# A change to a kernel

A Trainium2 kernel in raw Bass. Each change is traced through the code before it is run; then its result is given, and at the end why.

## The inputs

From the reference program:

~~~python
D_MODEL = 1024
BATCH = 1
SEQ = 512
DEPTH = 2
N_MIXERS = 2
EXPAND = 2
D_INNER = EXPAND * D_MODEL
EPS = 1e-6
GLA_HEADS = 4
GLA_KEY_DIM = D_MODEL // 2
GLA_DK = GLA_KEY_DIM // GLA_HEADS
GLA_DV = D_INNER // GLA_HEADS
GLA_GATE_RANK = 16
GLA_GATE_TAU = 16.0
GLA_CHUNK = 64
GLA_IN = 2 * GLA_KEY_DIM + 2 * D_INNER + GLA_GATE_RANK
S5_GROUP = 16
S5_GROUPS = D_INNER // S5_GROUP
S5_STATE = 64
S5_DT_MIN = 1e-3
S5_DT_MAX = 1e-1
S5_IN = 2 * D_INNER
N_GLA = (DEPTH + 1) // 2
N_S5 = DEPTH // 2
DEPTH_2 = 1
N_META = 16
ROPE_THETA = 10000.0
BLOCK_Q = 128
MLA_HEADS = 8
MLA_Q_RANK = 256
MLA_KV_RANK = 128
MLA_NOPE_DIM = 64
MLA_ROPE_DIM = 32
MLA_QK_DIM = MLA_NOPE_DIM + MLA_ROPE_DIM
MLA_V_DIM = 64
DSA_HEADS = 8
DSA_HEAD_DIM = 64
IDX_HEADS = 8
IDX_DIM = 64
TOPK_MAX = 256
MIX_WIDTH = MLA_HEADS * MLA_V_DIM + DSA_HEADS * DSA_HEAD_DIM
C_IN = sum(IN_SIZES)
D_FF_RAW = -(-8 * D_MODEL // 3)
D_FF = -(-D_FF_RAW // 256) * 256
_drawn_inputs = setup_inputs
def setup_inputs(seed=0):
    out = dict(first_inputs(seed))
    for name, value in second_inputs(seed + 1).items():
        if name != "x":
            out[name + "_2"] = value
    return out
def setup_inputs(seed=0):
    import zlib
    import numpy as np
    out = dict(_drawn_inputs(seed))
    spreads = {}
    factors = {'gla_norm': 3.199,
     'gla_head_gain': 5.782,
     's5_norm': 8.0,
     's5_lam_re': 8.0,
     's5_log_dt': 2.708,
     's5_b_re': 3.427,
     's5_b_im': 3.424,
     's5_c_re': 3.442,
     's5_c_im': 3.415,
     's5_b_glu': 8.0,
     'final_norm': 3.691,
     'attn_norm_g_2': 3.568,
     'mla_q_norm_g_2': 8.0,
     'mla_kv_norm_g_2': 8.0,
     'ffn_norm_g_2': 3.735,
     'final_norm_g_2': 2.783}
    for name, (base, spread) in spreads.items():
        noise = np.random.default_rng([zlib.crc32(name.encode()), seed]).standard_normal(out[name].shape)
        drawn = base * np.exp(spread * noise) if base else spread * noise
        out[name] = __import__('jax').numpy.asarray(drawn.astype(out[name].dtype))
    for name, factor in factors.items():
        out[name] = (out[name] * factor).astype(out[name].dtype)
    return out
~~~

## The kernel

This version passes the check below. Parts that the changes do not touch are left out, as marked.

~~~python
import math
from contextlib import ExitStack
import numpy as np
import concourse.bass as bass
from concourse import mybir
F32 = mybir.dt.float32
I32 = mybir.dt.int32
U32 = mybir.dt.uint32
F32R = mybir.dt.float32r
ALU = mybir.AluOpType
ACT = mybir.ActivationFunctionType
AX_X = mybir.AxisListType.X
P = 128
T = 512
D = 1024
KD = D // P
EPS = 1e-6
GH, GDK, GDV, GCH, GRANK, GTAU = 4, 128, 512, 64, 16, 16.0
DI = 2 * D
KI = DI // P
# ... lines 21 to 23 left out
SG, SGRP, SP_ = 128, 16, 64
TB = 8
NB = T // TB
NB1 = NB + 1
BG = 8
NBATCH = SG // BG
S5_FIRST = 4
# ... lines 31 to 39 stand in the diff
TPAD = 640
WIDE_UNITS = 5 * 4
ACC_AT = (0, 144, 416, 816, 1344)
MH, MQR, MKR, MNOPE, MROPE, MV = 8, 256, 128, 64, 32, 64
MQK = MNOPE + MROPE
# ... lines 45 to 55 left out
C_ID, C_ONE, C_SM, C_NM, C_NI, C_SG, C_NSG, C_EPS, C_HPI, C_N = 0, 128, 256, 768, 833, 898, 899, 900, 901, 902
C_GM, C_RST = 0, 512
R_C, R_S, R_MC, R_MS, R_P, R_MP, C_CB, R_N = 0, 528, 1056, 1584, 2112, 2240, 2368, 2896
PV_GLA, PV_BG, PV_HG, PV_S5, PV_BGLU, PV_DS, PV_FIN, PV_ATT, PV_GQ, PV_GKV, PV_FFN, PV_FIN2, PV_N = \
# ... lines 60 to 86 left out
    for width, rows, oc, os, op in ((DHD, range(P), R_C, R_S, R_P), (MROPE, range(P), R_MC, R_MS, R_MP)):
# ... lines 88 to 98 left out
        self.t, self.loads, self.slot = t, loads, t % 2
class Plan:
    def __init__(self):
        self.loads, self.tiles, self.last_use, self.value = [], {}, [], []
# ... lines 103 to 119 left out
def build(nc, a, out):
# ... lines 121 to 160 left out
        s5_tile("s5_u", m)
# ... lines 162 to 165 left out
    for stage, m in S5_LAST:
        s5_tile(stage, m)
    S5_LOAD = s5_load["s5_u", 0]
    S5_END = S5_LOAD + KI + KD
# ... lines 170 to 173 left out
    DVE_LOADS = range(LOWS[0].start, LOWS[-1].stop)
# ... lines 175 to 190 left out
    for _ in range(2):
        plan.tile("uqr", ld)
    for _ in range(MH // 2):
# ... lines 194 to 196 left out
    for _ in range(MH // 2):
        plan.tile("ukn", ld)
    for _ in range(3):
# ... lines 200 to 206 left out
    tiles = plan.tiles
    HALVES = [t.loads[0] for stage in ("gla_v", "vs", "ffn_down") for t in tiles[stage] if plan.last_use[t.loads[0]] == t.t]
    NORMS, norm_at = {}, [0, 0]
    for name, k in (("gla", KD), *[(f"head{h}", 4) for h in range(GH)], ("s5", KD), ("fin", KD), ("attn", KD),
                    ("ck", 3), ("ffn", KD), ("fin2", KD)):
        NORMS[name] = (norm_at[0], norm_at[1], k)
# ... lines 213 to 219 stand in the diff
        if counted:
            VALS[name] = val_at
# ... lines 222 to 228 left out
    with ExitStack() as ctx:
# ... lines 230 to 234 left out
        def place(name, shape, at=None, dt=F32):
            size = int(np.prod(shape[1:])) * 4
            off = (top[0] if at is None else at) + 31 & -32
            t = nc.alloc_sbuf_tensor_at(name, list(shape), dt, offset=off)
            if at is None:
                top[0] = off + size
            ends.append(off + size)
            return t, off + size
# ... lines 243 to 246 left out
        ring_lo, _ = place("ring_lo", [P, NSLOT, SLOT], ring_off, F32R)
        hi_off = top[0] + 31 & -32
        ring_hi = keep("ring_hi", [P, NSLOT, SLOT], F32R)
        con = keep("con", [P, C_N])
        pv = keep("pv", [P, PV_N])
        pvr_off = top[0] + 31 & -32
        pvr = keep("pvr", [P, 2 * P])
        sq = keep("sq", [P, 2, T2])
# ... lines 255 to 257 left out
        sg2pi = keep("sg2pi", [P, 1])
        warm = keep("warm", [P, 1])
        xt_off = top[0] + 31 & -32
        XT = keep("XT", [P, KD, T])
        lo = top[0] + 31 & -32
        K1 = 1024
        HTh, _ = place("HTh", [P, KD, T], lo, F32R)
        HTl, _ = place("HTl", [P, KD, T], lo + 16 * K1, F32R)
        QG, _ = place("QG", [P, GH, T], lo + 32 * K1)
        KG, _ = place("KG", [P, GH, T], lo + 40 * K1)
        LA, _ = place("LA", [P, GH, T], lo + 48 * K1)
        ATT = LA
        KE, _ = place("KE", [P, NPAIR, GH * GDK], lo + 56 * K1)
        V, _ = place("V", [P, NPAIR, DI], lo + 64 * K1)
        xtok, _ = place("xtok", [P, NPAIR, D], lo + 64 * K1)
# ... lines 273 to 280 left out
        S, _ = place("S", [P, 3, GH * GDV], lo)
        O, _ = place("O", [P, KI, T], lo + 96 * K1)
        Ol, _ = place("Ol", [P, KI, T], lo + 96 * K1, F32R)
        Oh, _ = place("Oh", [P, KI, T], lo + 64 * K1, F32R)
        HT2h, _ = place("HT2h", [P, KD, T], lo + 32 * K1, F32R)
        HT2l, _ = place("HT2l", [P, KD, T], lo + 48 * K1, F32R)
        SZ, _ = place("SZ", [P, 2, T], lo)
        gmask, o = place("gmask", [P, T], lo + 128 * K1)
        dec, _ = place("dec", [P, GH, NCH], o)
# ... lines 290 to 292 left out
        gdt, o = place("gdt", [P, 8], o)
        gt, o = place("gt", [P, 16, SP_], o)
# ... lines 295 to 336 stand in the diff
        U2hf, o = place("U2hf", [P, U2W], o, F32R)
        U2lf, att_lo = place("U2lf", [P, U2W], o, F32R)
# ... lines 339 to 343 left out
        OAh, _ = place("OAh", [P, KD, T], u2_lo, F32R)
        o = att_lo
        Vm, o = place("Vm", [P, 5, MH * MV], o)
        MT, _ = place("MT", [P, D], att_lo)
# ... lines 348 to 353 left out
        CK, _ = place("CK", [P, T2], att_lo)
        QR, _ = place("QR", [P, 2, T], oa_lo)
# ... lines 356 to 366 left out
        OAl, _ = place("OAl", [P, KD, T], oa_lo, F32R)
# ... lines 368 to 374 left out
        U3h, _ = place("U3h", [P, KD, T], xt_off, F32R)
        U3l, o = place("U3l", [P, KD, T], u2_lo, F32R)
        HF, _ = place("HF", [P, KF, T], o)
# ... lines 378 to 382 left out
        PS = ctx.enter_context(nc.psum_tensor("PS", [P, 4, 512], F32))
        PA = ctx.enter_context(nc.psum_tensor("PA", [P, 4, 512], F32))
        def sem(name):
            return ctx.enter_context(nc.semaphore(name))
        landed = [sem(f"landed{i}") for i in range(NSLOT)]
        tile_done = sem("tile_done")
        slot_free = [sem("slot_free0"), sem("slot_free1")]
        con_in, pv_in, x_in, wg_in, out_done = sem("con_in"), sem("pv_in"), sem("x_in"), sem("wg_in"), sem("out_done")
        pv_ps, pv_sb = sem("pv_ps"), sem("pv_sb")
        rs_ps = sem("rs_ps")
        squares_summed, half_used = sem("squares_summed"), sem("half_used")
        whi_ready, wlo_ready = sem("whi_ready"), sem("wlo_ready")
        val_ready, xhi_ready, xlo_ready = sem("val_ready"), sem("xhi_ready"), sem("xlo_ready")
        xT_ps, xT_sb = sem("xT_ps"), sem("xT_sb")
        sq_ready, sq_used, std_ready, rstd_ready, normed = (
            sem("sq_ready"), sem("sq_used"), sem("std_ready"), sem("rstd_ready"), sem("normed"))
# ... lines 399 to 402 left out
        keT_ps, keT_sb, att_ps, att_sb, kv_ps, S_ready, o_ps, o_sb = (
            sem("keT_ps"), sem("keT_sb"), sem("att_ps"), sem("att_sb"), sem("kv_ps"), sem("S_ready"), sem("o_ps"), sem("o_sb"))
        par_in, gx_ready, tp_ready, pt_ps, pt_sb, pw_ready, sin_ready = (
# ... lines 406 to 414 stand in the diff
            sem("km_ready"), sem("v_ps"), sem("m_ready"), sem("y_ps"), sem("y_sb"))
        frac_ready, rot_ready, dk_ready, rot_used, yd_ready, gelu_done = (
            sem("frac_ready"), sem("rot_ready"), sem("dk_ready"), sem("rot_used"), sem("yd_ready"), sem("gelu_done"))
        ident = con[:, C_ID:C_ID + P]
        ones = con[:, C_ONE:C_ONE + P]
        def read_out(eng, tile):
            eng.wait_ge(slot_free[tile.slot], tile.t // 2 + 1)
# ... lines 422 to 456 left out
        z_dram = nc.dram_tensor("z_gates", (DI, T), F32, kind="Internal").ap()
        g_dram = nc.dram_tensor("glu_parts", (DI, T), F32, kind="Internal").ap()
# ... lines 459 to 461 left out
        TWO_PI = 6.283185
        def by_block(ap):
            return ap.rearrange("p (n s) -> p s n", s=TB)
        def sn(ap):
            return ap.rearrange("p (s n) -> p s n", s=TB)
# ... lines 467 to 470 left out
        def parts_view(n, shape, at=0):
            return slot_view(n, shape, at, ring_hi), slot_view(n, shape, at, ring_lo)
        def both(pair, *index):
            return tuple(x[index] for x in pair)
# ... lines 475 to 483 left out
        def scale_rows(width):
            return PA[:, 0:2, :].rearrange("p a b -> p (a b)")[:, 0:width]
        def low_parts(eng, n):
            if n in DVE_LOADS:
                eng.wait_ge(wlo_dve, n - DVE_LOADS.start + 1)
            else:
# ... lines 490 to 495 stand in the diff
                eng.wait_ge(xlo_ready, sum(SPLITS["ckv"]))
            elif name in SPLITS:
# ... lines 498 to 504 left out
        def pe_program(pe):
            def weights_in(n):
                low_parts(pe, n)
            def open_tile(tile):
                weights_in(tile.loads[0])
                if tile.t >= 2:
                    pe.wait_ge(slot_free[tile.slot], tile.t // 2)
            def product(dst, w, x, start, stop):
                pe.matmul(dst, w[0], x[0], start=start, stop=False)
                pe.matmul(dst, w[0], x[1], start=False, stop=False)
                return pe.matmul(dst, w[1], x[0], start=False, stop=stop)
# ... lines 516 to 551 left out
            def single_stage(stage, rhs, split=None):
                for i, tile in enumerate(tiles[stage]):
                    w = parts_view(tile.loads[0], (KI, P))
                    feature_tile(tile, lambda k: both(w, slice(None), k), rhs, KI, split=split if i == 0 else None)
# ... lines 556 to 558 left out
            def token_stage(stage, x, ntiles, then=None):
                for i, tile in enumerate(tiles[stage]):
                    first = 2 * (i % ((ntiles + 1) // 2))
                    count = min(2, ntiles - first)
                    for j in range(2):
# ... lines 564 to 571 left out
                        else:
# ... lines 573 to 579 stand in the diff
                parts = [sq[:, (s0 + i) % 2, :] for i in range(k)]
# ... lines 581 to 584 left out
                for j, w in token_tiles(width):
                    for i, part in enumerate(parts):
# ... lines 587 to 597 stand in the diff
                if k >= 4:
# ... lines 599 to 667 left out
                    no += 1
# ... lines 669 to 675 stand in the diff
                    open_tile(tile)
                w = parts_view(tile.loads[0], (KD, 2 * P))
# ... lines 678 to 683 stand in the diff
                if k1 == KD:
                    ins.then_inc(tile_done, 1)
# ... lines 686 to 706 left out
            def additions(b):
# ... lines 708 to 711 left out
                for g in range(BG):
                    ins = pe.matmul(PA[:, 3, g * NB:(g + 1) * NB], WB[:, g, :], UB[:, b % 2, g, :], start=True, stop=True)
                ins.then_inc(v_ps, 1)
            def outputs(b):
# ... lines 716 to 719 left out
                for g in range(BG):
                    dst = PA[:, 0, g * NB:(g + 1) * NB]
# ... lines 722 to 746 stand in the diff
                    c_to_columns(b + 2)
# ... lines 748 to 771 left out
            for i, tile in enumerate(tiles["s5_glu"]):
                w = parts_view(tile.loads[0], (KD, 2 * P))
# ... lines 774 to 780 stand in the diff
                m = pe.transpose(PA[:, 2, k * NM:(k + 1) * NM], MT[0:NM, k * P:(k + 1) * P], con[0:NM, C_ID:C_ID + NM])
# ... lines 782 to 981 left out
        def act_program(act):
            chain = [0]
            def link(ins):
                chain[0] += 1
                ins.then_inc(act_chain, 1)
                act.wait_ge(act_chain, chain[0])
            def square(name, i, src, width):
                s0 = NORMS[name][0]
                if i == 0 and name in BEFORE and name != "attn":
                    norm_applied(act, BEFORE[name])
                if i >= 2 and name in WIDE:
                    act.wait_ge(squares_summed, summed(name, i - 2))
                elif s0 > 0 or i >= 2:
                    act.wait_ge(sq_used, s0 if name in WIDE else s0 + i - 1)
                act.activation(sq[:, (s0 + i) % 2, 0:width], src, ACT.Square).then_inc(sq_ready, 1)
            def std(name, width, dim):
                s0, n0, k = NORMS[name]
                if name == "attn":
                    norm_applied(act, "fin")
                link(act.activation(warm[:], con[:, C_EPS:C_EPS + 1], ACT.Sqrt))
                act.wait_ge(sq_used, s0 + k)
                for rows, cols in token_blocks(width):
                    m = act.activation(rsc[rows, cols], PA[rows, 3, cols], ACT.Sqrt, scale=1.0 / dim, bias=con[rows, C_EPS:C_EPS + 1])
                m.then_inc(std_ready, 1)
            def norm(name, src, width, dim):
                for i in range(NORMS[name][2]):
                    square(name, i, src(i), width)
                std(name, width, dim)
            def output_squares(stage, name, src):
                for i, tile in enumerate(tiles[stage]):
                    split_weights(tile.loads[-1] + 1)
                    if i > 0:
                        read_out(act, tiles[stage][i - 1])
                        square(name, i - 1, src(i - 1), T)
                    act.wait_ge(tile_done, tile.t + 1)
                read_out(act, tiles[stage][-1])
                square(name, KD - 1, src(KD - 1), T)
                std(name, T, D)
            done = [0]
            def split_weights(upto):
                while done[0] <= min(upto, len(plan.loads) - 1):
                    n = done[0]
                    done[0] += 1
                    act.wait_ge(landed[n % NSLOT], plan.value[n])
                    act.activation(ring_hi[:, n % NSLOT, 0:plan.size[n]], ring[:, n % NSLOT, 0:plan.size[n]], ACT.Copy)\
                        .then_inc(whi_ready, 1)
            def high(name, i, src, dst):
                if name in VALS:
                    act.wait_ge(val_ready, VALS[name] + i + 1)
                act.activation(dst, src, ACT.Copy).then_inc(xhi_ready, 1)
# ... lines 1032 to 1127 left out
            for i, tile in enumerate(tiles["gla_z"]):
# ... lines 1129 to 1134 left out
                act.wait_ge(tile_done, tile.t + 1)
                act.activation(SZ[:, i % 2, :], PS[:, 2 * tile.slot, :], ACT.Silu).then_inc(slot_free[tile.slot], 1)
# ... lines 1137 to 1165 stand in the diff
                act.wait_ge(c_ps, b + 1)
                if b >= 2:
                    act.wait_ge(w_ready, b - 1)
                act.activation(CZ[:, b % 2, :], PS[:, 3, 0:2 * P], ACT.Copy).then_inc(cz_sb, 1)
            def rotations_of(b):
                act.wait_ge(frac_ready, b + 1)
                act.activation(rot_s[:], rot_c[:], ACT.Sin, scale=sg2pi[:, 0:1]).then_inc(rot_ready, 1)
                act.wait_ge(rot_ready, 2 * b + 1)
                link(act.activation(rot_c[:], rot_c[:], ACT.Abs))
                act.activation(rot_c[:], rot_c[:], ACT.Sin, scale=-TWO_PI, bias=con[:, C_HPI:C_HPI + 1]).then_inc(rot_ready, 1)
                if b > 0:
                    act.wait_ge(m_ready, b)
                act.activation(dk[:, :, 1:NB1], r8f8[:, 0, b * BG:(b + 1) * BG].unsqueeze(2).broadcast_to([P, BG, NB]), ACT.Copy)\
                    .then_inc(dk_ready, 1)
            def b_rows(b, h):
                act.wait_ge(b_ps, 2 * b + h + 1)
                if b > 0 and h == 0:
                    act.wait_ge(v_ps, b)
                act.activation(WB[:, 4 * h:4 * h + 4, :], PS[:, 1, :].rearrange("p (g m) -> p g m", g=4), ACT.Copy).then_inc(wb_sb, 1)
            def masked(b):
# ... lines 1186 to 1190 left out
                for t in range(TB):
                    r, cols = slice(0, (t + 1) * SGRP), slice(t * SGRP, (t + 1) * SGRP)
                    ins = act.activation(KM[b % 2][r, :, cols], PA[r, 1:3, :].rearrange("p a (g m) -> p (a g) m", g=4)[:, :, cols], ACT.Copy)
                ins.then_inc(km_ready, 1)
            def outputs_of(b):
# ... lines 1196 to 1201 left out
                for t in range(TB):
                    act.dma_start(dst[t], YB[t * SGRP:(t + 1) * SGRP, :].rearrange("p (g n) -> p g n", g=BG)).then_inc(y_out, 16)
# ... lines 1204 to 1236 stand in the diff
                    masked(b + 1)
# ... lines 1238 to 1243 stand in the diff
            act.wait_ge(gelu_done, 12)
            for i in range(GA, 12):
                high("g", i, U[:, i, :], fresh(i)[0])
# ... lines 1247 to 1253 stand in the diff
            act.wait_ge(gelu_done, NBATCH)
            for i in range(12, NBATCH):
# ... lines 1256 to 1261 left out
            for i, tile in enumerate(tiles["s5_glu"]):
                split_weights(tile.loads[-1] + 1)
                read_out(act, tile)
                act.activation(sq[:, i % 2, 0:T], sq[:, i % 2, 0:T], ACT.Sigmoid, bias=pv[:, PV_BGLU + i:PV_BGLU + i + 1])\
                    .then_inc(sig_ready, 1)
# ... lines 1267 to 1274 stand in the diff
            act.wait_ge(mt_sb, 1)
            for i in range(KD):
# ... lines 1277 to 1398 left out
        def dve_program(dve):
            chain = [0]
            def link(ins):
                chain[0] += 1
                ins.then_inc(dve_chain, 1)
                dve.wait_ge(dve_chain, chain[0])
            def low(name, i, src, hi, lo_):
                dve.wait_ge(xhi_ready, SPLITS[name][0] + i + 1)
                dve.tensor_tensor(lo_, src, hi.bitcast(F32), ALU.subtract).then_inc(xlo_ready, 1)
            def sum_squares(name, i, width=T):
                s0, _, k = NORMS[name]
                if 0 < i < k - 1:
                    dve.wait_ge(sq_ready, s0 + i + 1)
                    if i > 1:
# ... lines 1413 to 1425 stand in the diff
                    dve.scalar_tensor_tensor(out=dst(i), in0=src(i), scalar=pv[:, gain + i:gain + i + 1], in1=scale_rows(width),
                                             op0=ALU.mult, op1=ALU.mult).then_inc(normed, 1)
                    if then:
                        then(i)
# ... lines 1430 to 1570 left out
            L, LI, CO = (PT[:, 0, :], PT[:, 1, :]), (PT[:, 2, :], PT[:, 3, :]), (PT[:, 4, :], PT[:, 5, :])
            def cmul(dst, x, y):
                link(tt(ctmp[:, 0, :], x[1], y[1], ALU.mult))
                link(tt(ctmp[:, 1, :], x[1], y[0], ALU.mult))
                link(tt(dst[0], x[0], y[0], ALU.mult))
                link(tt(dst[1], x[0], y[1], ALU.mult))
                link(tt(dst[0], dst[0], ctmp[:, 0, :], ALU.subtract))
                link(tt(dst[1], dst[1], ctmp[:, 1, :], ALU.add))
            def pw(i, k):
                return PW[:, 2 * i, k, :], PW[:, 2 * i + 1, k, :]
# ... lines 1581 to 1611 stand in the diff
                return ap.rearrange("p g j -> p g j").unsqueeze(2).broadcast_to([P, BG, TB, SGRP])
# ... lines 1613 to 1655 left out
            def low_weights(n):
# ... lines 1657 to 1687 stand in the diff
                    dve.wait_ge(xlo_ready, SPLITS["g"][0] + i + 1)
                    if i > GA:
# ... lines 1690 to 1696 left out
                if i >= 2:
                    dve.wait_ge(val_ready, VALS["z"] + i - 1)
                tt(sq[:, i % 2, 0:T], PS[:, 2 * tile.slot, :], SZ5[i % 2], ALU.add).then_inc(slot_free[tile.slot], 1)
# ... lines 1700 to 1707 stand in the diff
                tt(by_block(XT[:, i, :]), by_block(XT[:, i, :]), sn(PS[:, 2 * tile.slot, :]), ALU.add).then_inc(slot_free[tile.slot], 1)
                sum_squares("fin", i - 1)
            for tile in tiles["s5_out"][-2:]:
# ... lines 1711 to 1853 left out
        def pool_program(pool):
# ... lines 1855 to 1860 left out
            def split_weights(upto):
                while done[0] <= min(upto, len(plan.loads) - 1):
# ... lines 1863 to 1867 left out
                    pool.wait_ge(whi_ready, n + 1)
# ... lines 1869 to 1876 stand in the diff
                return ap.rearrange("p (g j) -> p g j", g=BG).unsqueeze(2).broadcast_to([P, BG, TB, SGRP])
# ... lines 1878 to 1880 left out
            def link(ins):
                chain[0] += 1
                ins.then_inc(pool_chain, 1)
# ... lines 1884 to 1891 stand in the diff
                    pool.wait_ge(y_ps, b - 2)
# ... lines 1893 to 1897 left out
            split_weights(tiles["s5_out"][-1].loads[0])
            pool.wait_ge(tile_done, tiles["s5_out"][-1].t + 1)
# ... lines 1900 to 1911 left out
        def sp_program(sp):
# ... lines 1913 to 1948 left out
            for n, parts in enumerate(plan.loads):
# ... lines 1950 to 1954 left out
                for src, at, shape, *cols in parts:
                    dst = slot_view(n, shape, at)
                    sp.dma_start(dst[:, :, cols[0]] if cols else dst, src).then_inc(landed[n % NSLOT], 16)
                if n == S5_LOAD:
# ... lines 1959 to 1965 stand in the diff
                    u_loads(1)
# ... lines 1967 to 1970 left out
                if n == S5_END - 1:
# ... lines 1972 to 1982 stand in the diff
                sp.dma_start(out[0, tt * P:(tt + 1) * P, :], OT[:, tt, :]).then_inc(out_done, 16)
            sp.wait_ge(out_done, 16 * NPAIR)
# ... lines 1985 to 2014 left out
~~~

## The check

Each version is built for the chip and then run in the instruction-level simulator with its race detector on. The run must end, and the outputs must be finite and agree with the reference within bounds. A version can fail by a data race, a semaphore race, a deadlock, NaN or inf, wrong values, a read of memory that it has not written, or a refusal by the build. The simulator fills memory that was never written with NaN and refuses most reads of bytes that still belong to an earlier tile. The race detector takes semaphore waits and drains, with what follows from them, as order. Queue order serves between TensorE's matmuls and transposes, except in the row-tile case below; on another engine it does not order a compute instruction's write after an earlier compute instruction's read, whatever the distance. It also counts as data races, when nothing orders them, two engines on one PSUM bank and 32-partition quadrant, reads included; two matmuls from different row tiles of one tiling mode into one bank and quadrant; and two Pool instructions in which different Q7 cores both read or both write the same 16 partitions, the cores being counted from each operand's start partition. A wait on an engine's compute instruction covers its earlier compute instructions. Most reads of SBUF or PSUM bytes last written under another tensor's name are refused, padding included.

## Change 1, to the kernel above

~~~diff
--- before.py
+++ after.py
@@ -31,9 +31,9 @@
 GA = 8
 DENSE = [tile for j in range(6) for tile in (("s5_u", 4 + 2 * j), ("s5_u", 5 + 2 * j), ("s5_z", 2 * j), ("s5_z", 2 * j + 1))]
 DENSE += [("s5_z", m) for m in range(12, 16)]
-BESIDE = [DENSE[3 * b:3 * b + 3] for b in range(8)] + [DENSE[24:26], DENSE[26:28]]
-BESIDE += [[None, ("glu_a", 0)]] + [[("glu_a", 2 * j + 1), ("glu_a", 2 * j + 2)] for j in range(5)]
-S5_LAST = [("glu_a", m) for m in range(11, 16)]
+BESIDE = [DENSE[3 * b:3 * b + 3] for b in range(9)] + [DENSE[27:]]
+BESIDE += [[("glu_a", 2 * j), ("glu_a", 2 * j + 1)] for j in range(6)]
+S5_LAST = [("glu_a", m) for m in range(12, 16)]
 NM = 16
 T2 = T + NM
 HALF = T2 // 2
@@ -213,7 +213,7 @@
         norm_at[0] += k
         norm_at[1] += 1
     SPLITS, VALS, split_at, val_at = {}, {}, 0, 0
-    for name, k, counted in (("gla", KD, 1), ("gla2", KD, 1), ("o", KI, 1), ("s5", KD, 1), ("g", KI, 0), ("z", KI, 1),
+    for name, k, counted in (("gla", KD, 1), ("gla2", KD, 1), ("o", KI, 1), ("s5", KD, 0), ("g", KI, 0), ("z", KI, 1),
                              ("attn", KD, 1), ("cq", 2, 1), ("ckv", 1, 1), ("oa", KD, 0), ("ffn", KD, 1), ("h", KF, 0)):
         SPLITS[name] = (split_at, k)
         split_at += k
@@ -295,42 +295,46 @@
         gi, o = place("gi", [P, SP_], o, I32)
         TPg, o = place("TPg", [P, 8, P], o)
         assert o <= lo + 128 * K1
-        PT, o = place("PT", [P, 8, P], lo + 26 * K1)
-        ctmp, o = place("ctmp", [P, 2, P], o)
         r8f8, _ = place("r8f8", [P, 2, P], pvr_off)
-        PW, o = place("PW", [P, 4, TB, SG], lo + 32 * K1)
+        HT5h, o = place("HT5h", [P, KD, T], lo, F32R)
         CN, o = place("CN", [P, 2, 3 * SP_], o)
         BZ, o = place("BZ", [P, 2, 2, BG, SGRP], o)
         CZ, o = place("CZ", [P, 2, 2 * P], o)
         dk, o = place("dk", [P, BG, NB1], o)
-        UB, o = place("UB", [P, 2, BG, NB], o)
+        rot_s, pt_off = place("rot_s", [P, BG, NB1], o)
+        assert pt_off >= lo + 24 * K1
+        PT, o = place("PT", [P, 8, P], pt_off)
+        ctmp, o = place("ctmp", [P, 2, P], o)
+        assert o <= lo + 32 * K1
+        UB, o = place("UB", [P, 2, BG, NB], pt_off)
         rot_c, o = place("rot_c", [P, BG, NB1], o)
-        rot_s, o = place("rot_s", [P, BG, NB1], o)
-        assert o <= lo + 64 * K1
-        U, _ = place("U", [P, KI, T], lo + 64 * K1)
-        HT5h, _ = place("HT5h", [P, KD, T], lo + 96 * K1, F32R)
-        HT5l, _ = place("HT5l", [P, KD, T], lo + 112 * K1, F32R)
+        assert o <= lo + 32 * K1
+        PW, o = place("PW", [P, 4, TB, SG], lo + 32 * K1)
+        HT5l, o = place("HT5l", [P, KD, T], o, F32R)
+        U, o = place("U", [P, KI, T], o)
+        assert o <= lo + 96 * K1
         def factor_at(name, off):
             return place(name, [P, BG, TB * SGRP], off)[0]
         KM = [factor_at(f"KM{p_}", xt_off + 4 * K1 * p_) for p_ in range(2)]
-        W1 = [factor_at("W10", lo), factor_at("W11", lo + 4 * K1), factor_at("W12", xt_off + 8 * K1)]
+        W1 = [factor_at("W10", lo + 96 * K1), factor_at("W11", lo + 100 * K1), factor_at("W12", xt_off + 8 * K1)]
         M, o = place("M", [P, BG, NB1], xt_off + 12 * K1)
         assert o <= lo
-        Bn = [factor_at(f"Bn{p_}", lo + (8 + 4 * p_) * K1) for p_ in range(2)]
-        w_tmp = factor_at("w_tmp", lo + 16 * K1)
-        WB = factor_at("WB", lo + 20 * K1)
-        b_tmp = factor_at("b_tmp", lo + 26 * K1)
+        Bn = [factor_at(f"Bn{p_}", lo + (104 + 4 * p_) * K1) for p_ in range(2)]
+        w_tmp = factor_at("w_tmp", lo + 112 * K1)
+        WB = factor_at("WB", lo + 116 * K1)
+        b_tmp = factor_at("b_tmp", lo + 120 * K1)
+        rs5, _ = place("rs5", [P, T], lo + 124 * K1)
         M_tmp, _ = place("M_tmp", [P, BG, NB1], lo + 128 * K1)
         YB, YIN = sq[:, 0, 0:T], sq[:, 1, 0:T]
         SZ5 = [rs1[:, 0:T], ssq[:, 0:T]]
-        Z, _ = place("Z", [P, KI, T], lo + 32 * K1)
-        Zl, _ = place("Zl", [P, KI, T], lo + 32 * K1, F32R)
+        Z, _ = place("Z", [P, KI, T], lo + 16 * K1)
+        Zl, _ = place("Zl", [P, KI, T], lo + 16 * K1, F32R)
         Ul, _ = place("Ul", [P, KI, T], lo + 64 * K1, F32R)
-        Uh, _ = place("Uh", [P, KI - GA, T], lo, F32R)
-        UAh, _ = place("UAh", [P, GA, T], lo + 96 * K1, F32R)
-        UAl, _ = place("UAl", [P, GA, T], lo + 112 * K1, F32R)
+        Uh, _ = place("Uh", [P, KI - GA, T], lo + 96 * K1, F32R)
+        UAh, _ = place("UAh", [P, GA, T], lo, F32R)
+        UAl, _ = place("UAl", [P, GA, T], lo + 48 * K1, F32R)
         ygate, _ = place("ygate", [P, T], lo + 128 * K1)
-        Zh, _ = place("Zh", [P, KI, T], lo + 96 * K1, F32R)
+        Zh = [place("Zh0", [P, KI // 2, T], lo + 48 * K1, F32R)[0], place("Zh1", [P, KI // 2, T], lo + 112 * K1, F32R)[0]]
         X2, o = place("X2", [P, KD, T2], lo)
         u2_lo = o
         U2W = KD * T2 + TPAD - T2
@@ -406,9 +410,10 @@
             sem("par_in"), sem("gx_ready"), sem("tp_ready"), sem("pt_ps"), sem("pt_sb"), sem("pw_ready"), sem("sin_ready"))
         u_out = [sem(f"u_out{i}") for i in range(4)]
         ub_in, y_out, y_in = [sem("ub_in_even"), sem("ub_in_odd")], sem("y_out"), sem("y_in")
-        z_out, z_in, xt_out, xt_in = [sem("z_out0"), sem("z_out1")], sem("z_in"), sem("xt_out"), sem("xt_in")
+        z_out, z_in, xt_out, xt_in = [sem("z_out0"), sem("z_out1")], [sem(f"z_in{i}") for i in range(4)], sem("xt_out"), sem("xt_in")
         km_zero, gz_ready, wlo_dve = sem("km_zero"), sem("gz_ready"), sem("wlo_dve")
         part_in, sig_ready = [sem("part_in0"), sem("part_in1")], sem("sig_ready")
+        rs5_used, zs_ready = sem("rs5_used"), sem("zs_ready")
         small_in = [sem("small_in0"), sem("small_in1")]
         c_ps, cz_sb, bf_ready, b_ps, wb_sb, w_ready, k_ps, km_ready, v_ps, m_ready, y_ps, y_sb = (
             sem("c_ps"), sem("cz_sb"), sem("bf_ready"), sem("b_ps"), sem("wb_sb"), sem("w_ready"), sem("k_ps"),
@@ -490,6 +495,8 @@
                 eng.wait_ge(wlo_ready, n + 1 - (len(DVE_LOADS) if n >= DVE_LOADS.stop else 0))
         def fresh(i):
             return (UAh[:, i, :], UAl[:, i, :]) if i < GA else (Uh[:, i - GA, :], Ul[:, i, :])
+        def zh(i):
+            return Zh[i // (KI // 2)][:, i % (KI // 2), :]
         HEAD_WITH = {0: 0, 2: 1, 6: 2, 10: 3}
         def norm_applied(eng, name):
             if name == "ck":
@@ -573,7 +580,7 @@
                             m.then_inc(tile_done, 1)
                         if then:
                             then(i, j)
-            def norm(name, width):
+            def norm_sums(name, width):
                 s0, n0, k = NORMS[name]
                 if name in BEFORE:
                     norm_applied(pe, BEFORE[name])
@@ -587,11 +594,15 @@
                         m = pe.matmul(PA[0:w, 3, j:j + 1], part[:, j * P:j * P + w], con[:, C_ONE:C_ONE + 1],
                                       start=i == 0, stop=i == len(parts) - 1)
                 m.then_inc(sq_used, k)
-                pe.wait_ge(rstd_ready, n0 + 1)
+            def norm_rows(name, width):
+                pe.wait_ge(rstd_ready, NORMS[name][1] + 1)
                 for j, w in token_tiles(width):
                     m = pe.matmul(scale_rows(width)[:, j * P:j * P + w], rsc[0:w, j:j + 1].broadcast_to([w, P]),
                                   con[0:w, C_ID:C_ID + w], start=True, stop=True)
                 m.then_inc(rs_ps, 1)
+            def norm(name, width):
+                norm_sums(name, width)
+                norm_rows(name, width)
             pe.wait_ge(con_in, 48)
             pe.wait_ge(x_in, 16 * NPAIR)
             for k in range(KD):
@@ -669,7 +680,6 @@
             pair_stage("gla_z", lambda k: both((HT2h, HT2l), slice(None), k), split="gla2",
                        then=lambda i: norm(f"head{HEAD_WITH[i]}", T) if i in HEAD_WITH else None)
             single_stage("gla_out", lambda k: both((Oh, Ol), slice(None), k), split="o")
-            norm("s5", T)
             def dense(stage, m, k0, k1):
                 tile = tiles[stage][m]
                 if k0 == 0:
@@ -678,6 +688,8 @@
                 for k in range(k0, k1):
                     if stage == "glu_a" and m == 0:
                         pe.wait_ge(xlo_ready, SPLITS["g"][0] + k + 1)
+                    if stage == "s5_u" and m == 0:
+                        pe.wait_ge(xlo_ready, SPLITS["s5"][0] + k + 1)
                     x = fresh(k) if stage == "glu_a" else both((HT5h, HT5l), slice(None), k)
                     ins = product(PS[:, 2 * tile.slot, 0:T], both(w, slice(None), k, slice((m % 2) * P, (m % 2 + 1) * P)),
                                   x, k == 0, k == KD - 1)
@@ -722,25 +734,19 @@
                     pe.matmul(dst, KM[b % 2][:, g, :], UB[:, b % 2, g, :], start=True, stop=False)
                     ins = pe.matmul(dst, W1[b % 3][:, g, :], M[:, g, 0:NB], start=False, stop=True)
                 ins.then_inc(y_ps, 1)
-            first = tiles["s5_u"][:S5_FIRST]
-            open_tile(first[0])
-            open_tile(first[1])
-            w = parts_view(first[0].loads[0], (KD, 2 * P))
-            for k in range(KD):
-                pe.wait_ge(xlo_ready, SPLITS["s5"][0] + k + 1)
-                for i in range(2):
-                    ins = product(PS[:, 2 * first[i].slot, 0:T], both(w, slice(None), k, slice(i * P, (i + 1) * P)),
-                                  both((HT5h, HT5l), slice(None), k), k == 0, k == KD - 1)
-                    if k == KD - 1:
-                        ins.then_inc(tile_done, 1)
             c_to_columns(0)
+            dense("s5_u", 0, 0, KD)
+            norm_sums("s5", T)
             c_to_columns(1)
-            dense("s5_u", 2, 0, KD)
+            dense("s5_u", 1, 0, 4)
+            norm_rows("s5", T)
+            dense("s5_u", 1, 4, KD)
             b_to_rows(0, 0)
-            dense("s5_u", 3, 0, 4)
+            dense("s5_u", 2, 0, 4)
             b_to_rows(0, 1)
-            dense("s5_u", 3, 4, KD)
+            dense("s5_u", 2, 4, KD)
             inside(0)
+            dense("s5_u", 3, 0, KD)
             for b in range(NBATCH):
                 beside = BESIDE[b]
                 if b + 2 < NBATCH:
@@ -774,7 +780,7 @@
                 if i == 0:
                     pe.wait_ge(xlo_ready, sum(SPLITS["g"]))
                 feature_tile(tile, lambda k: both(w, slice(None), k, slice((i % 2) * P, (i % 2 + 1) * P)), lambda k: fresh(GA + k), KI - GA)
-            single_stage("s5_out", lambda k: both((Zh, Zl), slice(None), k), split="z")
+            single_stage("s5_out", lambda k: (zh(k), Zl[:, k, :]), split="z")
             norm("fin", T)
             pe.wait_ge(mt_in, 16)
             for k in range(KD):
@@ -1137,29 +1143,39 @@
                 if i > 0:
                     high("o", i - 1, O[:, i - 1, :], Oh[:, i - 1, :])
             high("o", KI - 1, O[:, KI - 1, :], Oh[:, KI - 1, :])
-            output_squares("gla_out", "s5", lambda k: XT[:, k, :])
-            for i in range(KD):
-                high("s5", i, sq[:, i % 2, 0:T], HT5h[:, i, :])
+            def high_gained(i):
+                read_out(act, tiles["gla_out"][i])
+                act.activation(sn(HT5h[:, i, :]), by_block(XT[:, i, :]), ACT.Copy, scale=pv[:, PV_S5 + i:PV_S5 + i + 1])\
+                    .then_inc(xhi_ready, 1)
+            for i, tile in enumerate(tiles["gla_out"]):
+                split_weights(tile.loads[-1] + 1)
+                if i > 0:
+                    high_gained(i - 1)
+                    square("s5", i - 1, XT[:, i - 1, :], T)
+                act.wait_ge(tile_done, tile.t + 1)
+            high_gained(KD - 1)
+            square("s5", KD - 1, XT[:, KD - 1, :], T)
             def u_tile(m):
                 tile = tiles["s5_u"][m]
-                act.wait_ge(tile_done, tile.t + 1)
-                act.activation(U[:, m, :], PS[:, 2 * tile.slot, :], ACT.Copy).then_inc(slot_free[tile.slot], 1)
                 read_out(act, tile)
                 if m >= 4:
                     act.wait_ge(u_out[m % 4], 16 * (m // 4))
                 act.dma_start(u_dram[m * P:(m + 1) * P, :], U[:, m, :]).then_inc(u_out[m % 4], 16)
-            def resting_tile(stage, m):
-                tile = tiles[stage][m]
+            def z_tile(m):
+                read_out(act, tiles["s5_z"][m])
+                act.activation(SZ5[m % 2], SZ5[m % 2], ACT.Silu).then_inc(zs_ready, 1)
+                act.wait_ge(zs_ready, m + 1)
+                act.dma_start(z_dram[m * P:(m + 1) * P, :], SZ5[m % 2]).then_inc(z_out[m % 2], 16)
+            def part_tile(m):
+                tile = tiles["glu_a"][m]
+                n = KI + m
                 act.wait_ge(tile_done, tile.t + 1)
-                n = m if stage == "s5_z" else KI + m
-                if n >= 2:
-                    act.wait_ge(z_out[n % 2], 16 * (n // 2))
-                act.activation(SZ5[n % 2], PS[:, 2 * tile.slot, :], ACT.Silu if stage == "s5_z" else ACT.Copy)\
-                    .then_inc(slot_free[tile.slot], 1)
+                act.wait_ge(z_out[n % 2], 16 * (n // 2))
+                act.activation(SZ5[n % 2], PS[:, 2 * tile.slot, :], ACT.Copy).then_inc(slot_free[tile.slot], 1)
                 read_out(act, tile)
-                act.dma_start((z_dram if stage == "s5_z" else g_dram)[m * P:(m + 1) * P, :], SZ5[n % 2]).then_inc(z_out[n % 2], 16)
+                act.dma_start(g_dram[m * P:(m + 1) * P, :], SZ5[n % 2]).then_inc(z_out[n % 2], 16)
             def tile_out(stage, m):
-                u_tile(m) if stage == "s5_u" else resting_tile(stage, m)
+                {"s5_u": u_tile, "s5_z": z_tile, "glu_a": part_tile}[stage](m)
             def part_load(m):
                 act.dma_start(SZ5[m % 2], g_dram[m * P:(m + 1) * P, :]).then_inc(part_in[m % 2], 16)
             def columns(b):
@@ -1204,33 +1220,29 @@
             def gelu(b):
                 act.wait_ge(yd_ready, b + 1)
                 act.activation(U[:, b, :], U[:, b, :], ACT.Gelu_apprx_tanh).then_inc(gelu_done, 1)
+            columns(0)
+            std("s5", T, D)
+            columns(1)
             split_weights(S5_LOAD + 2)
             u_tile(0)
+            rotations_of(0)
+            b_rows(0, 0)
             u_tile(1)
-            columns(0)
-            columns(1)
+            b_rows(0, 1)
             u_tile(2)
-            b_rows(0, 0)
-            b_rows(0, 1)
+            masked(0)
             u_tile(3)
-            rotations_of(0)
-            masked(0)
             for b in range(NBATCH):
                 if b > 0:
                     outputs_of(b - 1)
                     for stage, m in BESIDE[b - 1][1:]:
                         tile_out(stage, m)
-                if b == GA + 2:
-                    act.wait_ge(gelu_done, GA)
-                    for i in range(GA):
-                        high("g", i, U[:, i, :], fresh(i)[0])
                 if b + 2 < NBATCH:
                     columns(b + 2)
                 split_weights(s5_used[b] + 2)
                 if b + 1 < NBATCH:
                     b_rows(b + 1, 0)
-                if BESIDE[b][0]:
-                    tile_out(*BESIDE[b][0])
+                tile_out(*BESIDE[b][0])
                 if b + 1 < NBATCH:
                     b_rows(b + 1, 1)
                     rotations_of(b + 1)
@@ -1238,6 +1250,10 @@
                 if b in (6, 9, 13):
                     for i in {6: range(4), 9: range(4, 8), 13: range(8, 12)}[b]:
                         gelu(i)
+                if b == GA + 1:
+                    act.wait_ge(gelu_done, GA)
+                    for i in range(GA):
+                        high("g", i, U[:, i, :], fresh(i)[0])
             outputs_of(NBATCH - 1)
             for stage, m in BESIDE[NBATCH - 1][1:]:
                 tile_out(stage, m)
@@ -1247,7 +1263,6 @@
             def last_out(m):
                 split_weights(tiles["glu_a"][m].loads[0] + 1)
                 tile_out("glu_a", m)
-            last_out(11)
             last_out(12)
             for b in range(12, NBATCH):
                 gelu(b)
@@ -1267,8 +1282,8 @@
                 if i + 2 < KI:
                     part_load(i + 2)
                 if i > 0:
-                    high("z", i - 1, Z[:, i - 1, :], Zh[:, i - 1, :])
-            high("z", KI - 1, Z[:, KI - 1, :], Zh[:, KI - 1, :])
+                    high("z", i - 1, Z[:, i - 1, :], zh(i - 1))
+            high("z", KI - 1, Z[:, KI - 1, :], zh(KI - 1))
             output_squares("s5_out", "fin", lambda k: XT[:, k, :])
             act.wait_ge(mt_ps, 1)
             act.activation(X2[:, :, 0:NM], PA[:, 2, 0:KD * NM].rearrange("p (k m) -> p k m", k=KD), ACT.Copy).then_inc(mt_sb, 1)
@@ -1413,13 +1428,14 @@
                         dve.wait_ge(squares_summed, summed(name, i - 1))
                     tt(ssq[:, 0:width], sq[:, (s0 + i - 1) % 2, 0:width] if i == 1 else ssq[:, 0:width],
                        sq[:, (s0 + i) % 2, 0:width], ALU.add).then_inc(squares_summed, 1)
-            def scales(name, width):
-                n0 = NORMS[name][1]
-                dve.wait_ge(std_ready, n0 + 1)
+            def inverse_std(name, width):
+                dve.wait_ge(std_ready, NORMS[name][1] + 1)
                 for rows, cols in token_blocks(width):
                     m = dve.reciprocal(rsc[rows, cols], rsc[rows, cols])
                 m.then_inc(rstd_ready, 1)
-                dve.wait_ge(rs_ps, n0 + 1)
+            def scales(name, width):
+                inverse_std(name, width)
+                dve.wait_ge(rs_ps, NORMS[name][1] + 1)
             def norm(name, src, dst, gain, width, then=None):
                 scales(name, width)
                 for i in range(NORMS[name][2]):
@@ -1581,31 +1597,29 @@
             for c in range(2):
                 link(dve.tensor_copy(pw(0, 0)[c], L[c]))
             cmul(pw(1, 0), CO, LI)
+            def low_gained(i):
+                read_out(dve, tiles["gla_out"][i])
+                dve.wait_ge(xhi_ready, SPLITS["s5"][0] + i + 1)
+                stt(out=sn(HT5l[:, i, :]), in0=by_block(XT[:, i, :]), scalar=pv[:, PV_S5 + i:PV_S5 + i + 1],
+                    in1=sn(HT5h[:, i, :].bitcast(F32)), op0=ALU.mult, op1=ALU.subtract).then_inc(xlo_ready, 1)
             for i, tile in enumerate(tiles["gla_out"]):
-                if i > 0:
-                    cmul(pw(0, i), pw(0, i - 1), L)
-                    cmul(pw(1, i), pw(1, i - 1), LI)
+                for j in (2 * i + 1, 2 * i + 2):
+                    if j < TB:
+                        cmul(pw(0, j), pw(0, j - 1), L)
+                        cmul(pw(1, j), pw(1, j - 1), LI)
+                if i == 4:
+                    link(dve.tensor_copy(r8f8[:], PT[:, 6:8, :]))
+                    link(ts(sg2pi[:, 0:1], con[:, C_SG:C_SG + 1], TWO_PI, None, ALU.mult))
+                    for part, scale in ((0, con[:, C_SG:C_SG + 1]), (1, -1.0), (3, con[:, C_NSG:C_NSG + 1])):
+                        v = PW[:, part, :, :].rearrange("p a b -> p (a b)")
+                        link(ts(v, v, scale, None, ALU.mult))
+                    dve.nop().then_inc(pw_ready, 1)
                 dve.wait_ge(tile_done, tile.t + 1)
                 dve.tensor_tensor(XT[:, i, :], XT[:, i, :], PS[:, 2 * tile.slot, :], ALU.add).then_inc(slot_free[tile.slot], 1)
                 sum_squares("s5", i - 1)
-            link(dve.tensor_copy(r8f8[:], PT[:, 6:8, :]))
-            link(ts(sg2pi[:, 0:1], con[:, C_SG:C_SG + 1], TWO_PI, None, ALU.mult))
-            sg, nsg = con[:, C_SG:C_SG + 1], con[:, C_NSG:C_NSG + 1]
-            for i, scale in ((0, sg), (1, -1.0), (3, nsg)):
-                v = PW[:, i, :, :].rearrange("p a b -> p (a b)")
-                link(ts(v, v, scale, None, ALU.mult))
-            dve.nop().then_inc(pw_ready, 1)
-            for tile in tiles["gla_out"][-2:]:
-                read_out(dve, tile)
-            scales("s5", T)
-            for i in range(KD + 1):
-                if i < KD:
-                    if i >= 2:
-                        dve.wait_ge(xlo_ready, SPLITS["s5"][0] + i - 1)
-                    stt(out=sn(sq[:, i % 2, 0:T]), in0=by_block(XT[:, i, :]), scalar=pv[:, PV_S5 + i:PV_S5 + i + 1],
-                        in1=by_block(scale_rows(T)), op0=ALU.mult, op1=ALU.mult).then_inc(val_ready, 1)
                 if i > 0:
-                    low("s5", i - 1, sq[:, (i - 1) % 2, 0:T], HT5h[:, i - 1, :], HT5l[:, i - 1, :])
+                    low_gained(i - 1)
+            low_gained(KD - 1)
             def factor(i, b):
                 return PW[:, i, :, b * BG:(b + 1) * BG].rearrange("p k g -> p g k").unsqueeze(3).broadcast_to([P, BG, TB, SGRP])
             def rows(ap):
@@ -1657,31 +1671,51 @@
                 at = slice(0, plan.size[n])
                 dve.wait_ge(whi_ready, n + 1)
                 tt(ring_lo[:, n % NSLOT, at], ring[:, n % NSLOT, at], ring_hi[:, n % NSLOT, at].bitcast(F32), ALU.subtract).then_inc(wlo_dve, 1)
+            def scaled(stage, m):
+                tile = tiles[stage][m]
+                dve.wait_ge(tile_done, tile.t + 1)
+                if stage == "s5_z" and m >= 2:
+                    dve.wait_ge(z_out[m % 2], 16 * (m // 2))
+                tt(U[:, m, :] if stage == "s5_u" else SZ5[m % 2], PS[:, 2 * tile.slot, :], rs5[:], ALU.mult)\
+                    .then_inc(slot_free[tile.slot], 1)
             link(dve.memset(dk[:].rearrange("p g n -> p (g n)"), 0.0))
             b_factors(0)
             turns(0)
+            inverse_std("s5", T)
             b_factors(1)
+            dve.wait_ge(rs_ps, NORMS["s5"][1] + 1)
+            dve.tensor_copy(sn(rs5[:]), by_block(scale_rows(T))).then_inc(rs5_used, 1)
+            dve.wait_ge(rs5_used, 1)
+            for m in range(S5_FIRST):
+                scaled("s5_u", m)
             dve.wait_ge(xt_out, 16)
             link(dve.memset(M[:].rearrange("p g n -> p (g n)"), 0.0))
             for b in range(NBATCH):
                 scan(b)
+                own_tiles = [tile for tile in BESIDE[b] if tile[0] != "glu_a"]
+                for tile in own_tiles[:1]:
+                    scaled(*tile)
                 if b + 1 < NBATCH:
                     turns(b + 1)
-                if b == GA + 2:
-                    for i in range(GA):
-                        low("g", i, U[:, i, :], *fresh(i))
                 for n in LOWS[b]:
                     low_weights(n)
                 if b + 2 < NBATCH:
                     b_factors(b + 2)
+                for tile in own_tiles[1:2]:
+                    scaled(*tile)
                 if b > 0:
                     add_skip(b - 1)
+                for tile in own_tiles[2:]:
+                    scaled(*tile)
+                if b == GA + 1:
+                    for i in range(GA):
+                        low("g", i, U[:, i, :], *fresh(i))
             add_skip(NBATCH - 1)
             dve.wait_ge(y_ps, NBATCH)
             for i in range(GA, KI):
                 low("g", i, U[:, i, :], *fresh(i))
-            dve.wait_ge(z_in, 16)
             for i, tile in enumerate(tiles["s5_glu"]):
+                dve.wait_ge(z_in[i // 4], 16)
                 if i < GA:
                     y = U[:, i, :]
                 else:
@@ -1700,8 +1734,8 @@
                 dve.wait_ge(sig_ready, i + 1)
                 tt(Z[:, i, :], Z[:, i, :], sq[:, i % 2, 0:T], ALU.mult).then_inc(val_ready, 1)
                 if i > 0:
-                    low("z", i - 1, Z[:, i - 1, :], Zh[:, i - 1, :], Zl[:, i - 1, :])
-            low("z", KI - 1, Z[:, KI - 1, :], Zh[:, KI - 1, :], Zl[:, KI - 1, :])
+                    low("z", i - 1, Z[:, i - 1, :], zh(i - 1), Zl[:, i - 1, :])
+            low("z", KI - 1, Z[:, KI - 1, :], zh(KI - 1), Zl[:, KI - 1, :])
             dve.wait_ge(xt_in, 16)
             for i, tile in enumerate(tiles["s5_out"]):
                 dve.wait_ge(tile_done, tile.t + 1)
@@ -1869,8 +1903,9 @@
                     pool.tensor_tensor(ring_lo[:, n % NSLOT, at], ring[:, n % NSLOT, at], ring_hi[:, n % NSLOT, at].bitcast(F32),
                                        ALU.subtract).then_inc(wlo_ready, 1)
                     low_parts(pool, n)
-            split_weights(DVE_LOADS.start - 1)
+            split_weights(DVE_LOADS.start - 2)
             pool.wait_ge(pw_ready, 1)
+            pool.wait_ge(tile_done, tiles["gla_out"][-1].t + 1)
             def factor(i, b):
                 return PW[:, i, :, b * BG:(b + 1) * BG].rearrange("p k g -> p g k").unsqueeze(3).broadcast_to([P, BG, TB, SGRP])
             def rows(ap):
@@ -1884,8 +1919,11 @@
                 pool.wait_ge(pool_chain, chain[0])
             for b in range(NBATCH):
                 p = b % 2
-                if b == 2:
+                if b == 1:
+                    split_weights(DVE_LOADS.start - 1)
                     pool.wait_ge(xt_out, 16)
+                    pool.wait_ge(xlo_ready, sum(SPLITS["s5"]))
+                    pool.wait_ge(sq_ready, NORMS["s5"][0] + KD)
                     for km in KM:
                         pool.memset(km[:], 0.0).then_inc(km_zero, 1)
                 if b >= 3:
@@ -1959,7 +1997,8 @@
                     factor_loads(0)
                     factor_loads(1)
                 if n == S5_LOAD + 2:
-                    sp.wait_ge(val_ready, VALS["s5"] + KD)
+                    for tile in tiles["gla_out"][-2:]:
+                        read_out(sp, tile)
                     sp.dma_start(xt_dram.rearrange("(k p) n -> p k n", p=P), XT[:]).then_inc(xt_out, 16)
                 if n == S5_LOAD + 3:
                     u_loads(0)
@@ -1972,11 +2011,15 @@
                     while batches < NBATCH:
                         beside_batch(batches)
                         batches += 1
+                if n == S5_END:
                     read_back(NBATCH - 1)
                     sp.wait_ge(y_ps, NBATCH)
                     for i in range(2):
                         sp.wait_ge(z_out[i], 16 * KI // 2)
-                    sp.dma_start(Z[:], z_dram.rearrange("(k p) n -> p k n", p=P)).then_inc(z_in, 16)
+                if n in (S5_END, S5_END + 1, S5_END + 2, S5_END + 3):
+                    q = slice(4 * (n - S5_END), 4 * (n - S5_END) + 4)
+                    sp.dma_start(Z[:, q, :], z_dram.rearrange("(k p) n -> p k n", p=P)[:, q, :]).then_inc(z_in[n - S5_END], 16)
+                if n == S5_END + 4:
                     sp.dma_start(XT[:], xt_dram.rearrange("(k p) n -> p k n", p=P)).then_inc(xt_in, 16)
             for tt in range(NPAIR):
                 sp.wait_ge(ot_sb, tt + 1)
~~~

### Trace

1. The diff in order.
- BESIDE/S5_LAST: tile schedule, batches 0 to 15.
- "s5" leaves VALS.
- Placements: HT5h, CN, BZ, CZ, dk, rot_s, PT, ctmp, UB, rot_c, HT5l, U, W1, Bn, w_tmp, WB, b_tmp, new rs5, Z, Zl, Uh, UAh, UAl, Zh in two halves.
- Semaphores: z_in becomes four; rs5_used and zs_ready are new.
- PE: norm split into norm_sums (PA bank 3) and norm_rows (PA bank 0), run between the dense tiles.
- ACT: high_gained, z_tile, part_tile, new startup order, "g" highs moved to b 9.
- DVE: low_gained, scaled, powers earlier, own_tiles.
- Pool: one split load deferred to b 1, KM clearing at b 1.
- SP: xt store wait, Z loaded in quarters.

2. Schedule. DENSE has 24+4 = 28 entries. BESIDE[0..8] takes 27, BESIDE[9] holds only s5_z 15, and batches 10 to 15 take glu_a 0..11: 9+1+6 = 16 lists. S5_LAST takes 12..15, and `last_out(11)` goes with it. The printed users of BESIDE take `[0]` and `[1:]`, so a list of one serves. PE's use of the list is left out.

3. Space. HT5h ends at 16384 from lo; CN 1536, BZ 2048, CZ 2048, dk 2080, rot_s 2080 give pt_off 26176, above 24576. PT 4096 and ctmp 1024 end at 31296; UB 4096 and rot_c 2080 end at 32352, below 32768. PW 32K to 48K, HT5l to 64K, U to 96K: the last assert holds with equality. The factors run from 96K to 124K, and rs5 from 124K to 126K.

4. Does HT5h overwrite live bytes? S and SZ lay at lo. ACT writes HT5h after `read_out(act, tiles["gla_out"][i])`; gla_out consumed all of "o", whose values required SZ, and PE's earlier reads are covered by tile_done. HT5l lies over HT2l, read in gla_z; DVE has waited for a gla_out tile. Closed. CN moves from over HT2l to over S; any wait that protected HT2l to the end of gla_z also covers S, which SZ had already replaced. factor_loads' own wait is left out.

5. UB and rot_c share bytes with PT and ctmp. Last PT reads: the cmul calls and the r8f8 copy, all linked, in gla_out trips 0 to 4. The powers go j = 1,2; 3,4; 5,6; 7, so trip 4 scales complete PW rows. UB's DMA follows u_out, which follows DVE's scaled tile; rot_c is DVE's own write after the links. Closed.

6. Pool writes W10, W11 and w_tmp over Ol. The added `pool.wait_ge(tile_done, tiles["gla_out"][-1].t + 1)` orders this after PE's reads. KM over XT: at b 1 Pool waits for xt_out, all xlo (hence all xhi reads) and all s5 squares. M's memset on DVE follows xt_out and std_ready. All readers of XT are covered.

7. Numbers. high_gained stores gain*x in block order through `sn(...)` from `by_block(...)`; low_gained subtracts it from the same product. rs5 is copied with the same permutation, so `scaled` multiplies PSUM columns by the matching 1/rms. One PSUM input and one SBUF input are legal on DVE. RAW on rs5 is closed by `dve.wait_ge(rs5_used, 1)`; RAW on XT by `read_out(dve, ...)`.

8. Norm banks. norm_sums writes PA bank 3 after dense u0; ACT reads it in std after sq_used. The next PE write there is additions(0), which needs u data stored by ACT after std. norm_rows at width 512 writes PA bank 0 only; DVE's copy follows rs_ps. Bank 0's next writer is outputs(0), which needs M from scan(0), later on DVE; its wait lines are left out, standing ahead of the matmuls. inside(0) uses banks 1 and 2.

9. Startup: can the three engines wait in a ring? PE: c0, u0, sums, c1, u1 half, rows, u1, b_to_rows(0,0), u2 half, b_to_rows(0,1), u2, inside(0), u3. ACT: columns(0), std, columns(1), splits to S5_LOAD+2, u0, rotations, b_rows, u1, b_rows, u2, masked(0), u3. DVE: b_factors(0), turns(0), inverse_std, b_factors(1), rs5, u0..u3. Highs for S5_LOAD come in gla_out's `split_weights(tile.loads[-1] + 1)`. std needs u0, which needs no slot held by ACT. Rows need inverse_std, which needs std. masked(0) needs KM cleared at Pool b 1, which needs xt_out (SP after gla_out evacuations) and a split of DVE_LOADS.start-1. Each wait points backwards, provided that load is at most S5_LOAD+2; its value is left out.

10. Middle batches: does DVE stall on own_tiles? In trip b `scaled(*own_tiles[0])` precedes `low_weights` of LOWS[b]. If the low part for beside[0] belonged to LOWS[b], PE and DVE would wait on each other. For b 0, beside[0] is u4 in load S5_LOAD+2, handled by Pool if start is S5_LOAD+3. ACT's lookahead is s5_used[b]+2; LOWS's definition is left out, and no printed line puts that load in the same batch. This stays open without a finding.

11. z staging. scaled z m waits `z_out[m % 2]` at 16*(m//2); z14 waits 112, reached after z12's store in ACT's b 8, before which ACT needs only earlier DVE work. z15 needs z13, stored at ACT's b 9 start after outputs_of(8). glu_a 0 has n = 16 and waits 128, exactly eight z stores. zs_ready rises in m order. slot_free increments come from DVE and then ACT, yet tile t opens only after t-2 is freed, so they are ordered.

12. UAh over HT5h, UAl over HT5l. Last reader is z15. ACT's highs at b 9 follow `tile_out(*BESIDE[9][0])`, whose read_out implies tile_done of z15; DVE's lows follow scaled(z15). gelu(4..7) runs earlier in that trip, and gelu_done 8 is awaited. PE's glu_a 0 waits xlo for each k. Closed.

13. End phase. Z at 16K to 48K replaces CN through PW; SP waits y_ps 16, which follows every factor use. Zh0 replaces UAl, read only by glu_a, all before s5_glu. Zh1 replaces w_tmp, WB, b_tmp and rs5, all finished; Uh at 96K to 112K stays apart. Quarters: z_in[i // 4] from S5_END+0..3, while tile 12 needs load S5_END+6, so SP issues them first. The XT reload at S5_END+4 follows the y_ps wait. MT at about lo+50.4K lay over Zl k 9 to 11 before and lies over Zh0 now, both read until s5_out ends.

14. VALS["s5"]: its printed users are replaced, and norm_applied's branch for names in SPLITS is left out; a lookup there would fail the build, but "ck" visibly waits on xlo_ready and not on val_ready.

15. Weighing. No printed line yields a race, an unwritten read or a wrong value. The riskiest new access is UAh over HT5h, closed by z15's read_out. The remaining risk is the unseen LOWS order of step 10, a possible deadlock. The forecast is a pass.

Verdict before the run: it passes the check (chance of passing: 73 in 100).

### Result

The version passed the check. It also gave the right result on a Trainium2 chip.

## Why change 1 passed

A near version failed with a semaphore race:

~~~text
SemaphoreRace: DVE (I-12640) waits for semaphore $166 z_in >= 16, which can be met by SP (I-15060) (incremented it to 16) and also by SP (I-15063) (incremented it to 32): on hardware the wait may pass after either.
~~~

From that version to this one:

~~~diff
--- before.py
+++ after.py
@@ -411,5 +411,5 @@
         u_out = [sem(f"u_out{i}") for i in range(4)]
         ub_in, y_out, y_in = [sem("ub_in_even"), sem("ub_in_odd")], sem("y_out"), sem("y_in")
-        z_out, z_in, xt_out, xt_in = [sem("z_out0"), sem("z_out1")], sem("z_in"), sem("xt_out"), sem("xt_in")
+        z_out, z_in, xt_out, xt_in = [sem("z_out0"), sem("z_out1")], [sem(f"z_in{i}") for i in range(4)], sem("xt_out"), sem("xt_in")
         km_zero, gz_ready, wlo_dve = sem("km_zero"), sem("gz_ready"), sem("wlo_dve")
         part_in, sig_ready = [sem("part_in0"), sem("part_in1")], sem("sig_ready")
@@ -1716,5 +1716,5 @@
                 low("g", i, U[:, i, :], *fresh(i))
             for i, tile in enumerate(tiles["s5_glu"]):
-                dve.wait_ge(z_in, 16 * (i // 4 + 1))
+                dve.wait_ge(z_in[i // 4], 16)
                 if i < GA:
                     y = U[:, i, :]
@@ -2019,5 +2019,5 @@
                 if n in (S5_END, S5_END + 1, S5_END + 2, S5_END + 3):
                     q = slice(4 * (n - S5_END), 4 * (n - S5_END) + 4)
-                    sp.dma_start(Z[:, q, :], z_dram.rearrange("(k p) n -> p k n", p=P)[:, q, :]).then_inc(z_in, 16)
+                    sp.dma_start(Z[:, q, :], z_dram.rearrange("(k p) n -> p k n", p=P)[:, q, :]).then_inc(z_in[n - S5_END], 16)
                 if n == S5_END + 4:
                     sp.dma_start(XT[:], xt_dram.rearrange("(k p) n -> p k n", p=P)).then_inc(xt_in, 16)
~~~

The change splits the one `Z` load into four quarter loads, all issued by SP and read by DVE in `s5_glu` trips 0 to 15. Here it could most easily have broken. In the near version all four loads raise one `z_in`, and DVE waits for `16 * (i // 4 + 1)`. The message reports exactly that: a wait for `z_in >= 16` that either of two SP loads can meet, "incremented it to 16" or "incremented it to 32".

The rule comes from the message and from the Trainium skill's DMA page: DMAs on one queue need not complete in order, each engine posts its own +1, and two DMAs in flight on one semaphore can fill each other's count. On a chip, then, `z_in >= 16` could pass before the first quarter had wholly landed, and DVE could read stale `Z`.

In this version `sem(f"z_in{i}") for i in range(4)` gives each load its own semaphore. The quarter loads that SP issues at n = S5_END to S5_END+3 each add 16 to `z_in[n - S5_END]`, and `dve.wait_ge(z_in[i // 4], 16)` can be met by that one load alone. Trip i uses quarter i // 4, which matches `q = slice(4 * (n - S5_END), ...)`. The kernel before the change had one load and one wait for 16, so no second increment existed.

The trace in hindsight. The forecast was right, but the deciding risk was barely seen. Step 13 recites "z_in[i // 4] from S5_END+0..3" and closes on issue order, "so SP issues them first", never saying that a shared count would race; step 15 names UAh over HT5h as riskiest instead. Step 11's count holds: z14 waits 112, glu_a 0 waits 128. Step 3's sums hold: 26176, 31296, 32352. Step 2 says that the printed users of BESIDE take `[0]` and `[1:]`, which passes over DVE's `own_tiles`: it walks all of `BESIDE[b]`, and its slices serve a list of one as well. Steps 2, 4, 5, 8, 9, 10 and 14 rest partly on left-out lines. The pass settles, for the simulator, step 10's open LOWS order, step 9's load bound and step 14's lookup; one chip run also gave the right result.

To carry over. When one DMA load is split into several whose consumer waits part by part, check that each part in flight has its own semaphore, because a rising threshold on a shared one can be met by a later part that is ordered neither after the wait nor after the increments that the wait counts.
